# Start-up phase of a hybrid attention kernel: modulation-weight prefetch over two tile pools, Sqrt table warm-up, later weight splitting and later residual stores

A Trainium2 kernel in Tile, reviewed for correctness before it was run.

## The reference

~~~python
import math
import jax, jax.numpy as jnp
from jax import lax
import numpy as np
D_MODEL = 2048
BATCH = 1
SEQ = 512
DEPTH = 2
GRID_W = 64
CTX_LEN = 256
D_MIX = D_MODEL
MLA_V = 128
MLA_NOPE = 128
MLA_ROPE = 64
MLA_W = D_MIX // 2
MLA_HEADS = MLA_W // MLA_V
MLA_Q_RANK = 512
MLA_KV_RANK = 256
MLA_SCALE = (MLA_NOPE + MLA_ROPE) ** -0.5
MLA_QB = 128
LRU_W = D_MIX // 4
LRU_BLOCKS = 8
LRU_BW = LRU_W // LRU_BLOCKS
LRU_CONV = 4
LRU_C = 8.0
RET_HEADS = 4
RET_DH = 128
RET_W = RET_HEADS * RET_DH
RET_CHUNK = 128
RET_K_SCALE = RET_DH ** -0.5
ROPE_BASE = 10000.0
LN_EPS = 1e-5
RMS_EPS = 1e-6
ALPHA = (2 * DEPTH) ** 0.25
BETA = (8 * DEPTH) ** -0.25
SPLITS = (MLA_Q_RANK, MLA_KV_RANK, MLA_ROPE, MLA_W,
          LRU_W, LRU_W,
          RET_W, RET_W, RET_W, RET_W)
MIX_IN = sum(SPLITS)
kernel_name = 'hybrid_mla_rglru_retention_dit'
def layer_norm(x, g=None, b=None):
    xf = x.astype(jnp.float32)
    mu = jnp.mean(xf, axis=-1, keepdims=True)
    var = jnp.mean(jnp.square(xf - mu), axis=-1, keepdims=True)
    y = (xf - mu) * lax.rsqrt(var + LN_EPS)
    if g is not None:
        y = y * g.astype(jnp.float32) + b.astype(jnp.float32)
    return y.astype(x.dtype)
def rms_norm(x, g):
    xf = x.astype(jnp.float32)
    y = xf * lax.rsqrt(jnp.mean(jnp.square(xf), axis=-1, keepdims=True) + RMS_EPS)
    return (y * g.astype(jnp.float32)).astype(x.dtype)
def split_cols(u):
    offsets = np.cumsum(SPLITS)[:-1].tolist()
    return jnp.split(u, offsets, axis=-1)
def ada_mod(cond, w, b):
    m = jax.nn.silu(cond) @ w + b
    return jnp.split(m, 3, axis=-1)
def axial_rope_tables(rows, dim, dtype):
    row = jnp.repeat(jnp.arange(rows, dtype=jnp.float32), GRID_W)
    col = jnp.tile(jnp.arange(GRID_W, dtype=jnp.float32), rows)
    quarter = dim // 4
    inv = ROPE_BASE ** (-jnp.arange(quarter, dtype=jnp.float32) / quarter)
    ang = jnp.stack([row[:, None] * inv, col[:, None] * inv], axis=1)
    return jnp.cos(ang).astype(dtype), jnp.sin(ang).astype(dtype)
def apply_rope(x, cos, sin):
    shp = x.shape
    xr = x.reshape(shp[:-1] + (2, 2, shp[-1] // 4))
    if x.ndim == 4:
        cos, sin = cos[:, None], sin[:, None]
    x1, x2 = xr[..., 0, :], xr[..., 1, :]
    out = jnp.stack([x1 * cos - x2 * sin, x2 * cos + x1 * sin], axis=-2)
    return out.reshape(shp)
def mla_queries(q_lat, g, w_uq):
    B, T, _ = q_lat.shape
    q = (rms_norm(q_lat, g) @ w_uq).reshape(B, T, MLA_HEADS, MLA_NOPE + MLA_ROPE)
    return q[..., :MLA_NOPE], q[..., MLA_NOPE:]
def mla_kv(kv_lat, g, w_ukv):
    B, T, _ = kv_lat.shape
    kv = (rms_norm(kv_lat, g) @ w_ukv).reshape(B, T, MLA_HEADS, MLA_NOPE + MLA_V)
    return kv[..., :MLA_NOPE], kv[..., MLA_NOPE:]
def mla_scores(qn, qr, kn, kr):
    return jnp.einsum('bqhd,bkhd->bhqk', qn, kn) + jnp.einsum('bqhd,bkd->bhqk', qr, kr)
def softmax_attend(s, v):
    p = jax.nn.softmax(s.astype(jnp.float32) * MLA_SCALE, axis=-1).astype(v.dtype)
    return jnp.einsum('bhqk,bkhd->bqhd', p, v)
def mla_latent(qn, qr, kn_all, kr_all, v_all):
    B, T = qn.shape[:2]
    nb = T // MLA_QB
    def to_blocks(a):
        return a.reshape((B, nb, MLA_QB) + a.shape[2:]).swapaxes(0, 1)
    def block(args):
        bqn, bqr = args
        return softmax_attend(mla_scores(bqn, bqr, kn_all, kr_all), v_all)
    o = lax.map(block, (to_blocks(qn), to_blocks(qr)))
    return o.swapaxes(0, 1).reshape(B, T, MLA_W)
def mla_mixer(q_lat, kv_lat, k_rope, gate, q_lat_c, kv_lat_c, k_rope_c, gate_c,
              q_norm_g, kv_norm_g, w_uq, w_ukv, cos, sin, need_ctx_out):
    kn_c, v_c = mla_kv(kv_lat_c, kv_norm_g, w_ukv)
    kn, v = mla_kv(kv_lat, kv_norm_g, w_ukv)
    kr = apply_rope(k_rope, cos, sin)
    qn, qr = mla_queries(q_lat, q_norm_g, w_uq)
    qr = apply_rope(qr, cos, sin)
    kn_all = jnp.concatenate([kn_c, kn], axis=1)
    kr_all = jnp.concatenate([k_rope_c, kr], axis=1)
    v_all = jnp.concatenate([v_c, v], axis=1)
    y = mla_latent(qn, qr, kn_all, kr_all, v_all) * jax.nn.silu(gate)
    yc = None
    if need_ctx_out:
        B, L = q_lat_c.shape[:2]
        qn_c, qr_c = mla_queries(q_lat_c, q_norm_g, w_uq)
        o_c = softmax_attend(mla_scores(qn_c, qr_c, kn_c, k_rope_c), v_c)
        yc = o_c.reshape(B, L, MLA_W) * jax.nn.silu(gate_c)
    return y, yc
def short_conv(x, w, b):
    T = x.shape[1]
    left = LRU_CONV // 2
    xp = jnp.pad(x, ((0, 0), (left, LRU_CONV - 1 - left), (0, 0)))
    return sum(xp[:, k:k + T] * w[k] for k in range(LRU_CONV)) + b
def block_diag(x, w, b):
    B, T, _ = x.shape
    y = jnp.einsum('btgi,gij->btgj', x.reshape(B, T, LRU_BLOCKS, LRU_BW), w)
    return y.reshape(B, T, LRU_W) + b
def rglru_coeffs(x, w_r, b_r, w_i, b_i, lam):
    r = jax.nn.sigmoid(block_diag(x, w_r, b_r))
    i = jax.nn.sigmoid(block_diag(x, w_i, b_i))
    log_a = -LRU_C * r * jax.nn.softplus(-lam)
    a = jnp.exp(log_a)
    return a, jnp.sqrt(-jnp.expm1(2.0 * log_a)) * (i * x)
def _lin_combine(e1, e2):
    a1, b1 = e1
    a2, b2 = e2
    return a1 * a2, a2 * b1 + b2
def linear_scan(a, b, h0, reverse):
    if reverse:
        b = b.at[:, -1].add(a[:, -1] * h0)
    else:
        b = b.at[:, 0].add(a[:, 0] * h0)
    _, h = lax.associative_scan(_lin_combine, (a, b), axis=1, reverse=reverse)
    return h
def rglru_mixer(x_lat, gate, x_ctx, gate_c, conv_w, conv_b, w_r, b_r, w_i, b_i, lam, need_ctx_out):
    xl = short_conv(x_lat, conv_w, conv_b)
    xc = short_conv(x_ctx, conv_w, conv_b)
    outs, outs_c = [], []
    for d, reverse in ((0, False), (1, True)):
        a_c, b_c = rglru_coeffs(xc, w_r[d], b_r[d], w_i[d], b_i[d], lam[d])
        h_c = linear_scan(a_c, b_c, jnp.zeros_like(xc[:, 0]), reverse)
        h_c_last = h_c[:, 0] if reverse else h_c[:, -1]
        a, b = rglru_coeffs(xl, w_r[d], b_r[d], w_i[d], b_i[d], lam[d])
        outs.append(linear_scan(a, b, h_c_last, reverse))
        outs_c.append(h_c)
    y = (outs[0] + outs[1]) * jax.nn.silu(gate)
    yc = (outs_c[0] + outs_c[1]) * jax.nn.silu(gate_c) if need_ctx_out else None
    return y, yc
def retention_dir(q, k, v, log_g, r0, include_diag):
    B, T, H, dk = q.shape
    nc = T // RET_CHUNK
    qc = q.reshape(B, nc, RET_CHUNK, H, dk)
    kc = k.reshape(B, nc, RET_CHUNK, H, dk)
    vc = v.reshape(B, nc, RET_CHUNK, H, v.shape[-1])
    idx = jnp.arange(RET_CHUNK, dtype=jnp.float32)
    diff = idx[:, None] - idx[None, :]
    mask = diff >= 0 if include_diag else diff > 0
    decay = jnp.where(mask[None], jnp.exp(jnp.where(mask, diff, 0.0)[None] * log_g[:, None, None]), 0.0)
    decay = decay.astype(q.dtype)
    s = jnp.einsum('bcqhd,bckhd->bchqk', qc, kc) * decay
    inner = jnp.einsum('bchqk,bckhe->bcqhe', s, vc)
    zeta = jnp.exp((RET_CHUNK - 1 - idx)[:, None] * log_g[None]).astype(q.dtype)
    xi = jnp.exp((idx + 1)[:, None] * log_g[None]).astype(q.dtype)
    g_chunk = jnp.exp(RET_CHUNK * log_g).astype(q.dtype)[:, None, None]
    kv_chunk = jnp.einsum('bckhd,kh,bckhe->bchde', kc, zeta, vc)
    def step(r, kv):
        return g_chunk * r + kv, r
    _, r_prev = lax.scan(step, r0, kv_chunk.swapaxes(0, 1))
    cross = jnp.einsum('bcqhd,qh,cbhde->bcqhe', qc, xi, r_prev)
    return (inner + cross).reshape(B, T, H, v.shape[-1])
def retention_ctx_state(k, v, log_g, reverse):
    L = k.shape[1]
    pos = jnp.arange(L, dtype=jnp.float32)
    expo = pos if reverse else (L - 1 - pos)
    w = jnp.exp(expo[:, None] * log_g[None]).astype(k.dtype)
    return jnp.einsum('blhd,lh,blhe->bhde', k, w, v)
def bidir_retention(q, k, v, log_g, r_f, r_b):
    flip = lambda a: jnp.flip(a, axis=1)
    fwd = retention_dir(q, k, v, log_g[0], r_f, True)
    bwd = flip(retention_dir(flip(q), flip(k), flip(v), log_g[1], r_b, False))
    return fwd + bwd
def head_norm(o):
    B, T = o.shape[:2]
    return layer_norm(o).reshape(B, T, RET_W)
def retention_mixer(q, k, v, gate, q_c, k_c, v_c, gate_c, decay_raw, cos, sin, need_ctx_out):
    log_g = jax.nn.log_sigmoid(decay_raw.astype(jnp.float32))
    heads = lambda a: a.reshape(a.shape[0], a.shape[1], RET_HEADS, RET_DH)
    q = apply_rope(heads(q), cos, sin)
    k = apply_rope(heads(k), cos, sin) * RET_K_SCALE
    v = heads(v)
    kc = heads(k_c) * RET_K_SCALE
    vc = heads(v_c)
    r_f = retention_ctx_state(kc, vc, log_g[0], False)
    r_b = retention_ctx_state(kc, vc, log_g[1], True)
    y = head_norm(bidir_retention(q, k, v, log_g, r_f, r_b)) * jax.nn.silu(gate)
    yc = None
    if need_ctx_out:
        zeros = jnp.zeros_like(r_f)
        yc = head_norm(bidir_retention(heads(q_c), kc, vc, log_g, zeros, zeros)) * jax.nn.silu(gate_c)
    return y, yc
def setup_inputs(seed: int = 0) -> dict:
    key = jax.random.key(seed)
    ks = jax.random.split(key, 22)
    f32 = jnp.float32
    nrm = lambda k, shape, s: jax.random.normal(k, shape, f32) * s
    L = DEPTH
    u = jax.random.uniform(ks[17], (L, 2, LRU_W), f32, 0.9, 0.999)
    a0 = u ** (1.0 / LRU_C)
    lru_lambda = jnp.log(a0) - jnp.log1p(-a0)
    gamma0 = 1.0 - 2.0 ** (-5.0 - jnp.arange(RET_HEADS, dtype=f32))
    ret_decay = jnp.log(gamma0) - jnp.log1p(-gamma0) + nrm(ks[18], (L, 2, RET_HEADS), 0.05)
    return {
        'x': nrm(ks[0], (BATCH, SEQ, D_MODEL), 1.0),
        'c': nrm(ks[1], (BATCH, D_MODEL), 1.0),
        'ctx': nrm(ks[2], (BATCH, CTX_LEN, D_MODEL), 1.0),
        'c_ctx': nrm(ks[3], (D_MODEL,), 1.0),
        'w_ada': nrm(ks[4], (L, D_MODEL, 3 * D_MODEL), 0.5 * D_MODEL ** -0.5),
        'b_ada': nrm(ks[5], (L, 3 * D_MODEL), 0.02),
        'w_in': nrm(ks[6], (L, D_MODEL, MIX_IN), D_MODEL ** -0.5),
        'mla_q_norm_g': 1.0 + nrm(ks[7], (L, MLA_Q_RANK), 0.02),
        'mla_kv_norm_g': 1.0 + nrm(ks[8], (L, MLA_KV_RANK), 0.02),
        'mla_w_uq': nrm(ks[9], (L, MLA_Q_RANK, MLA_HEADS * (MLA_NOPE + MLA_ROPE)), MLA_Q_RANK ** -0.5),
        'mla_w_ukv': nrm(ks[10], (L, MLA_KV_RANK, MLA_HEADS * (MLA_NOPE + MLA_V)), MLA_KV_RANK ** -0.5),
        'lru_conv_w': nrm(ks[11], (L, LRU_CONV, LRU_W), LRU_CONV ** -0.5),
        'lru_conv_b': nrm(ks[12], (L, LRU_W), 0.02),
        'lru_w_r': nrm(ks[13], (L, 2, LRU_BLOCKS, LRU_BW, LRU_BW), LRU_BW ** -0.5),
        'lru_b_r': nrm(ks[14], (L, 2, LRU_W), 0.02),
        'lru_w_i': nrm(ks[15], (L, 2, LRU_BLOCKS, LRU_BW, LRU_BW), LRU_BW ** -0.5),
        'lru_b_i': nrm(ks[16], (L, 2, LRU_W), 0.02),
        'lru_lambda': lru_lambda,
        'ret_decay': ret_decay,
        'w_out': nrm(ks[19], (L, D_MIX, D_MODEL), BETA * D_MIX ** -0.5),
        'ln_g': 1.0 + nrm(ks[20], (L, D_MODEL), 0.02),
        'ln_b': nrm(ks[21], (L, D_MODEL), 0.02),
    }
def reference(x, c, ctx, c_ctx, w_ada, b_ada, w_in, mla_q_norm_g, mla_kv_norm_g, mla_w_uq, mla_w_ukv,
              lru_conv_w, lru_conv_b, lru_w_r, lru_b_r, lru_w_i, lru_b_i, lru_lambda, ret_decay,
              w_out, ln_g, ln_b):
    rows = x.shape[1] // GRID_W
    cos_m, sin_m = axial_rope_tables(rows, MLA_ROPE, x.dtype)
    cos_r, sin_r = axial_rope_tables(rows, RET_DH, x.dtype)
    h = layer_norm(x)
    hc = layer_norm(ctx)
    for l in range(DEPTH):
        need_ctx_out = l < DEPTH - 1
        sh, sc, gt = ada_mod(c, w_ada[l], b_ada[l])
        shc, scc, gtc = ada_mod(c_ctx, w_ada[l], b_ada[l])
        u = split_cols((h * (1.0 + sc[:, None]) + sh[:, None]) @ w_in[l])
        uc = split_cols((hc * (1.0 + scc) + shc) @ w_in[l])
        y_mla, yc_mla = mla_mixer(u[0], u[1], u[2], u[3], uc[0], uc[1], uc[2], uc[3],
                                  mla_q_norm_g[l], mla_kv_norm_g[l], mla_w_uq[l], mla_w_ukv[l],
                                  cos_m, sin_m, need_ctx_out)
        y_lru, yc_lru = rglru_mixer(u[4], u[5], uc[4], uc[5], lru_conv_w[l], lru_conv_b[l],
                                    lru_w_r[l], lru_b_r[l], lru_w_i[l], lru_b_i[l], lru_lambda[l],
                                    need_ctx_out)
        y_ret, yc_ret = retention_mixer(u[6], u[7], u[8], u[9], uc[6], uc[7], uc[8], uc[9],
                                        ret_decay[l], cos_r, sin_r, need_ctx_out)
        y = jnp.concatenate([y_mla, y_lru, y_ret], axis=-1) @ w_out[l]
        h_new = layer_norm(ALPHA * h + gt[:, None] * y, ln_g[l], ln_b[l])
        if need_ctx_out:
            yc = jnp.concatenate([yc_mla, yc_lru, yc_ret], axis=-1) @ w_out[l]
            hc = layer_norm(ALPHA * hc + gtc * yc, ln_g[l], ln_b[l])
        h = h_new
    return h
_drawn_inputs = setup_inputs
def setup_inputs(seed=0):
    import zlib
    import numpy as np
    out = dict(_drawn_inputs(seed))
    spreads = {}
    factors = {'ctx': 3.165,
     'b_ada': 3.589,
     'mla_q_norm_g': 8.0,
     'mla_kv_norm_g': 8.0,
     'mla_w_uq': 8.0,
     'mla_w_ukv': 3.19,
     'lru_conv_b': 5.293,
     'lru_w_r': 3.268,
     'lru_b_r': 21.718,
     'lru_b_i': 8.0,
     'ret_decay': 21.992}
    for name, (base, spread) in spreads.items():
        noise = np.random.default_rng([zlib.crc32(name.encode()), seed]).standard_normal(out[name].shape)
        drawn = base * np.exp(spread * noise) if base else spread * noise
        out[name] = __import__('jax').numpy.asarray(drawn.astype(out[name].dtype))
    for name, factor in factors.items():
        out[name] = (out[name] * factor).astype(out[name].dtype)
    return out
~~~

## The kernel before

This version passed the check below.

Parts that the change does not touch are left out, as marked.

~~~python
import math
from contextlib import ExitStack
import numpy as np
import concourse.bacc as bacc
import concourse.bass as bass
import concourse.tile as tile
from concourse import bass_utils, mybir
from concourse._compat import with_exitstack
F32 = mybir.dt.float32
F32R = mybir.dt.float32r
AF = mybir.ActivationFunctionType
OP = mybir.AluOpType
AX = mybir.AxisListType
P = 128
D = 2048
NK = D // P
DEPTH = 2
T_LAT = 512
T_CTX = 256
GRID_W = 64
ALPHA = (2 * DEPTH) ** 0.25
LN_EPS = 1e-5
RMS_EPS = 1e-6
MLA_SCALE = (128 + 64) ** -0.5
RET_SCALE = 128 ** -0.5
ROPE_BASE = 10000.0
TX = 1408
LATE = 8
EARLY = (5, 6)
SPLIT = 7
POOL = (1, 3, 4, 6, 7)
SLACK = [1.9, 0.3, -0.3, -0.5, 2.5]
AHEAD = 12
KEEP = {"l": 10, "c": 0}
RANK = (2, 1, 0, 3)
ROOM = 1.8
NT = {"l": T_LAT, "c": T_CTX}
OFF = {"l": 0, "c": 512}
YORD = [8, 9, 10, 11, 12, 13, 14, 15, 0, 1, 2, 3, 4, 5, 6, 7]
PAR = {}
# ... lines 41 to 45 left out
NPAR = _n
RET_PERM = np.array([(m // 32) * 64 + b * 32 + m % 32
# ... lines 48 to 69 left out
def hybrid_kernel(ctx: ExitStack, tc: tile.TileContext, a, out_l):
    nc = tc.nc
    ep = ctx.enter_context
    cst = ep(tc.tile_pool(name="cst", bufs=1))
    wst = ep(tc.tile_pool(name="wst", bufs=3))
    whl = ep(tc.tile_pool(name="whl", bufs=5))
    adp = ep(tc.tile_pool(name="adp", bufs=3))
    bigp = ep(tc.tile_pool(name="bigp", bufs=2))
    lp = ep(tc.tile_pool(name="lp", bufs=48))
    cp = ep(tc.tile_pool(name="cp", bufs=50))
    smp = ep(tc.tile_pool(name="smp", bufs=2))
    psA = ep(tc.tile_pool(name="psA", bufs=2, space=bass.MemoryType.PSUM))
    psB = ep(tc.tile_pool(name="psB", bufs=4, space=bass.MemoryType.PSUM))
    dr = ep(tc.tile_pool(name="dr", bufs=1, space=bass.MemoryType.DRAM))
    names = iter(range(10 ** 9))
    def nm(s):
        return f"{s}_{next(names)}"
    def LT(dt=F32):
        return lp.tile([P, 512], dt, name=nm("L"), tag="L")
    def CT(dt=F32):
        return cp.tile([P, 256], dt, name=nm("C"), tag="C")
    def ST(s, dt=F32):
        return LT(dt) if s == "l" else CT(dt)
    def BIG():
        return bigp.tile([P, 1552], F32, name=nm("big"), tag="big")
    def SM(w, tag, bufs=2):
        return smp.tile([P, w], F32, name=nm(tag), tag=tag, bufs=bufs)
# ... lines 97 to 105 left out
    class Engine:
        def __init__(self, ns, fixed, per):
            self.ns, self.fixed, self.per, self.free, self.func = ns, fixed, per, 0.0, None
        def note(self, o, ins, func=None):
            ks = [key(v) for v in ins]
            t = max([clk[0], self.free, touch.get(key(o), 0.0)] + [ready.get(k, 0.0) for k in ks])
            t += self.fixed + self.per * max([elems(o)] + [elems(v) for v in ins])
            if func not in (None, AF.Copy, AF.Identity, AF.Square):
# ... lines 114 to 117 left out
            ready[key(o)] = touch[key(o)] = t + 0.15
            for k in ks:
                touch[k] = max(touch.get(k, 0.0), t)
        def __getattr__(self, name):
# ... lines 122 to 127 left out
    V = Engine(nc.vector, 0.07, 0.00104)
    S = Engine(nc.scalar, 0.1, 0.00085)
    G = Engine(nc.gpsimd, 0.15, 0.0021)
    dma_free = [0.0]
    def fetch(o, i):
        nc.sync.dma_start(o, i)
        dma_free[0] = max(dma_free[0], clk[0]) + elems(o) * 512 / 360e3
        ready[key(o)] = dma_free[0] + 2.2
    act = S.activation
    tt = V.tensor_tensor
    ts = V.tensor_scalar
    stt = V.scalar_tensor_tensor
    def copyA(o, i):
        act(o, i, AF.Copy)
    def psum(pool, w, tag):
        t = pool.tile([P, w], F32, name=nm("p" + tag.lower()), tag=tag)
# ... lines 144 to 178 left out
    class Weights:
        def __init__(self, srcs, packed):
            self.srcs, self.packed, self.n, self.st, self.hl = srcs, packed, 0, {}, {}
        def load(self, i):
            if i < len(self.srcs) and i not in self.st:
                st = wst.tile([P, 1024], F32, name=nm("ws"), tag="ws")
                fetch(st, self.srcs[i])
                self.st[i] = st
        def high(self, i):
            if i < 2 * len(self.srcs) and i not in self.hl:
                self.load(i // 2)
                hi = whl.tile([P, 512], F32R, name=nm("wh"), tag="wh")
                lo = whl.tile([P, 512], F32R, name=nm("wl"), tag="wl", bufs=4)
# ... lines 192 to 198 left out
                self.hl[i] = [hi, lo, src]
        def low(self, i):
            if i in self.hl and self.hl[i][2] is not None:
                hi, lo, src = self.hl[i]
# ... lines 203 to 211 left out
        def prepare(self, i):
            for k in range(5):
                self.high(i + k)
                if k < 4:
                    self.low(i + k)
        def get(self):
            i = self.n
            self.n += 1
            self.prepare(i)
            self.load((i + 5) // 2)
            self.load((i + 7) // 2)
            return self.hl.pop(i)[:2]
    bg, later, lanes = [], [], []
# ... lines 225 to 244 left out
    def resume(lst, t):
        try:
            t[1] = when(next(t[0]))
        except StopIteration:
            lst.remove(t)
# ... lines 250 to 258 left out
        for t in list(bg[:1 if any(t[2] for t in bg[:2]) else 2]):
            for _ in range(4):
                if t in bg and t[1] <= clk[0] and max(V.free, S.free) - clk[0] < (t[3] or SLACK[4 if busy[0] else 0]):
                    resume(bg, t)
        for t in list(lanes):
            if t[1] <= clk[0] and V.free - clk[0] < SLACK[3 if busy[0] else 2 if any(b[2] for b in bg) else 1]:
                resume(lanes, t)
    def flush():
        while later:
            later.pop(0)[1]()
    def run(g):
        while True:
            try:
                next(g)
            except StopIteration as e:
                return e.value
    def drain():
        while bg:
            clk[0] += 0.5
            step()
    def mm3(pss, wa, wb, xs, first, last, pause=None):
        for ps, (xh, xl) in zip(pss, xs):
            mm(ps, wa, xh, start=first, stop=False)
            mm(ps, wa, xl, start=False, stop=False)
        if pause:
            pause()
        for ps, (xh, xl) in zip(pss, xs):
            mm(ps, wb, xh, start=False, stop=last)
    ident = cst.tile([P, P], F32, name="ident")
    fetch(ident, a["ident"])
    cvec = cst.tile([P, NK, 2], F32, name="cvec")
    fetch(cvec, a["cc"])
    par = cst.tile([P, DEPTH, NPAR], F32, name="par")
    fetch(par, a["par"])
    ones = cst.tile([P, P], F32, name="ones")
    V.memset(ones, 1.0 / P)
    one32 = cst.tile([P, 32], F32, name="one32")
    V.memset(one32, 1.0)
    cond = LT().rearrange("p (k c) -> p k c", c=32)
    V.memset(cond, 0.0)
    cond2 = cst.tile([P, NK, 2], F32, name="cond2")
    act(cond2, cvec, AF.Silu)
    V.tensor_copy(cond[:, :, 0:2], cond2)
    lns = cst.tile([P, 1], F32, name="lns")
    V.memset(lns, math.log(RET_SCALE))
    tiny = cst.tile([P, 1], F32, name="tiny")
    V.memset(tiny, 1e-35)
    ada = [cst.tile([P, 48, 2], F32, name=f"ada{l}") for l in range(DEPTH)]
    GB = [cst.tile([P, 2, 2, NK], F32, name=f"gb{l}") for l in range(DEPTH)]
    spt = cst.tile([P, 16 * DEPTH], F32, name="spt")
    def pv(l, k, i, n=1):
        o = PAR[k][0] + i
        return par[:, l, o:o + n]
    class Ada:
        def __init__(self, order):
            self.todo = [(cbs, n, q) for cbs in order for n in range(len(cbs)) for q in range(8)]
            self.w, self.n, self.nl = {}, 0, 0
        def load(self, i, slot):
            while self.nl < min(i, len(self.todo)):
                cbs, n, q = self.todo[self.nl]
                w = slot()
                fetch(w, a["wada"][cbs[n], :, q * 512:(q + 1) * 512])
                self.w[self.nl] = w
                self.nl += 1
        def steps(self, slot, ahead):
            cbs = self.todo[self.n][0]
            ps = PB()
            for n in range(len(cbs)):
                for q in range(0, 8, 2):
                    self.load(self.n + ahead, slot)
                    for g in range(4):
                        w = self.w[self.n + g // 2]
                        mm(ps[32 * g:32 * g + 32, n * 256:n * 256 + 256], cond[:, 2 * q + g, :],
                           w[:, (g % 2) * 256:(g % 2) * 256 + 256], start=(q == 0), stop=(q == 6),
                           tile_position=(0, 32 * g))
                    for _ in range(2):
                        self.w.pop(self.n)
                        self.n += 1
                    self.load(self.n + ahead, slot)
                    yield 0
            ev = LT()
            copyA(ev, ps)
            yield 3
            yield 0
            pt = PB()
            for k in range(2 * len(cbs)):
                transpose(pt[:, k * P:(k + 1) * P], ev[:, k * P:(k + 1) * P])
            yield 0
            for n, cb in enumerate(cbs):
                v = pt[:, n * 256:n * 256 + 256].rearrange("p (k g r) -> p k r g", k=2, g=4)[:, :, 0:2, :]
                o = ada[0][:, 2 * cb:2 * cb + 2, :]
                V.tensor_reduce(o, v, axis=AX.X, op=OP.add)
                tt(o, o, pv(0, "b_ada", 2 * cb, 2).unsqueeze(2).to_broadcast([P, 2, 2]), op=OP.add)
    def ada_rest(blocks):
        todo = [(i, k) for i in range(len(blocks)) for k in range(NK)]
        w = {}
        def load(n):
            if n < len(todo):
                i, k = todo[n]
                w[n] = adp.tile([P, 512], F32, name=nm("aw"), tag="aw")
                fetch(w[n], a["wadb"][i, k])
        for n in range(3):
            load(n)
        yield w[0]
        for i, (l, b) in enumerate(blocks):
            cs = 1 if l == DEPTH - 1 and b >= 8 else 2
            acc = [adp.tile([P, 512], F32, name=nm("acc"), tag=f"acc{c}", bufs=1) for c in range(cs)]
            for k in range(NK):
# ... lines 367 to 374 left out
                del w[n]
                load(n + 3)
                if n + 1 in w:
                    yield w[n + 1]
# ... lines 379 to 381 left out
            for c in range(cs):
                for h in range(2):
                    g = 64 * c + 32 * h
                    mm(ps[g:g + 32, 0:256], one32, acc[c][:, 256 * h:256 * h + 256], start=True, stop=True,
                       tile_position=(0, g), skip_group_check=True)
            yield ps
# ... lines 388 to 408 left out
    def gb_block(l, j, n):
        for i in range(2):
            G = GB[l][:, i, 0, j:j + n]
            B = GB[l][:, i, 1, j:j + n]
# ... lines 413 to 424 left out
    def softplus_neg():
# ... lines 426 to 430 left out
        tt(e3, v, q3, op=OP.min)
        act(e, e, AF.Exp)
        yield e
        ts(s, e, 2.0, None, op0=OP.add)
# ... lines 435 to 444 left out
        ts(q, q, 0.0, None, op0=OP.max)
        tt(spt, q, acc, op=OP.add)
    def rsq(v, w):
        r, t = SM(w, "rsq_r"), SM(w, "rsq_t")
        act(t, v, AF.Sqrt)
        yield t
        V.reciprocal(r, t)
# ... lines 452 to 477 left out
    class Stat:
# ... lines 479 to 484 left out
        def add(self, j, z, shifted=False):
            T = self.T
# ... lines 487 to 492 left out
            if j == 0:
                G.tensor_copy(self.sd, z)
                act(self.qd, z, AF.Square)
                return
            G.tensor_tensor(self.sd, self.sd, z, op=OP.add)
            if j > 1:
                tt(self.qd, self.qd, self.sq, op=OP.add)
            act(self.sq, z, AF.Square)
            if j == NK - 1:
                tt(self.qd, self.qd, self.sq, op=OP.add)
        def finish(self, eps):
# ... lines 504 to 506 left out
            for i in range(2 * n):
                mm(ps[:, i:i + 1], (self.sd, self.qd)[i // n][:, i % n * P:i % n * P + P], one32[:, 0:1],
                   start=i == 0, stop=i == 2 * n - 1, skip_group_check=True)
            s, q = ps[:, 0:n], ps[:, n:2 * n]
# ... lines 511 to 528 left out
    def dram(name, n, w, dt=F32):
        return [dr.tile([P, w], dt, name=f"{name}{i}", tag=f"{name}{i}") for i in range(n)]
    res = {s: dram(f"res_{s}", NK, NT[s]) for s in "lc"}
    yd = {(s, k): dram(f"y{k}_{s}", NK, NT[s]) for s in "lc" for k in "hl"}
    gd = {s: dram(f"g_{s}", 8, NT[s]) for s in "lc"}
    def store(o, i, d=2.0):
        defer(max(ready.get(key(i), 0.0) - clk[0], 0.0) + 0.2, lambda: nc.sync.dma_start(o, i))
    def spill_y(i, s, yh, yl):
        store(yd[s, "h"][i], yh.bitcast(F32))
        store(yd[s, "l"][i], yl.bitcast(F32))
    x = {}
    def xget(s, k):
# ... lines 541 to 544 left out
    def x_high(l, s, j, z):
        i = 0 if s == "l" else 1
        xm, (xh, xl) = ST(s), pair(s)
        if l > 0:
            act(xm, z, AF.Identity, scale=GB[l][:, i, 0, j:j + 1], bias=GB[l][:, i, 1, j:j + 1])
        else:
            ts(xm, z, GB[l][:, i, 0, j:j + 1], GB[l][:, i, 1, j:j + 1], op0=OP.mult, op1=OP.add)
# ... lines 552 to 556 left out
    OUT = [[(m, "lc" if m >= LATE else "l") for m in range(NK)] + [(m, "c") for m in range(LATE)],
           [(m, "l") for m in (*range(NK), *range(NK - SPLIT, NK))]]
    wsrc, packed = [], set()
    for l in range(DEPTH):
        wsrc += [a["wing"][l, j] for j in range(8)]
        tiles = iter(range(len(mtiles(l))))
        for kind, _ in mtiles(l):
            if kind == "mla_kr":
                packed.add(len(wsrc))
                wsrc += [a["wkr"][l]]
            else:
                i = next(tiles)
                wsrc += [a[f"win{l}"][i, b] for b in range(2)]
        wsrc += [a["wmla"][l, i] for i in range(10)]
        wsrc += [a["wout"][l, m, b] for m, _ in OUT[l] for b in range(2)]
    W = Weights(wsrc, packed)
# ... lines 573 to 616 left out
    SHUF = [(i + 16) % 32 for i in range(32)]
    def rope(raw, cs):
        yield raw
        sw, sh = LT(), LT()
        V.stream_shuffle(sh, raw, SHUF)
        G.tensor_tensor(sw, raw, cs[0], op=OP.mult)
# ... lines 623 to 626 left out
    def rope_tables(k):
        t = [cst.tile([P, 512], F32, name=nm("cs"), tag=f"cs{i}") for i in range(2)]
# ... lines 629 to 635 left out
    PAD = {"l": 0, "c": 516}
# ... lines 637 to 646 left out
    def lru(l, j, pad, gate, segs):
        st = LT()
        fetch(st, a["gw"][l, j])
        yield pad
# ... lines 651 to 664 left out
        HALF = [slice(0, 64), slice(64, 128)]
# ... lines 666 to 675 left out
        for d in range(2):
# ... lines 677 to 686 left out
            for gi, bias in ((0, "b_r"), (1, "b_i")):
                for s in "lc":
                    g[d, gi, s] = ST(s)
                    for b in range(2):
                        o = HALF[b ^ gi]
                        act(g[d, gi, s][HALF[b]], pss[b, s][o], AF.Sigmoid, bias=pv(l, bias, 4 * d + j)[o])
                yield
            give(3)
        aa, hs = {}, {}
        k8 = []
        for d in range(2):
            k8.append(SM(3, "k8"))
            for i, f in enumerate((-8.0, -16.0, 8.0)):
                ts(k8[d][:, i:i + 1], spt[:, 16 * l + 4 * d + j:16 * l + 4 * d + j + 1], f, None, op0=OP.mult)
        old = None
        for d, s in ((0, "c"), (0, "l"), (1, "c"), (1, "l"), (None, None)):
            new = None
            if s:
                r, i = g[d, 0, s], g[d, 1, s]
                aa[d, s], e2 = ST(s), ST(s)
                G.tensor_tensor(i, i, xc[s], op=OP.mult)
                act(e2, r, AF.Exp, scale=k8[d][:, 1:2])
                act(aa[d, s], r, AF.Exp, scale=k8[d][:, 0:1])
                act(r, r, AF.Tanh, scale=k8[d][:, 2:3])
                new = e2, r
            if old:
# ... lines 713 to 715 left out
        for d in range(2):
            for s in "cl":
                yield g[d, 0, s]
                act(g[d, 0, s], g[d, 0, s], AF.Sqrt, bias=tiny)
        for d in range(2):
            for s in "cl":
# ... lines 722 to 742 left out
    def silu_tiles(pss):
        r = {}
        for s, ps in pss.items():
            r[s] = ST(s)
            act(r[s], ps, AF.Silu)
        return r
    def raw_tiles(pss):
# ... lines 750 to 754 left out
    def ret_decay(l, h):
        t, u = BIG(), BIG()
        fetch(t[:, :TX], a["xtab"])
        yield t
        nf, nb = (spt[:, 16 * l + 8 + 4 * d + h:16 * l + 9 + 4 * d + h] for d in range(2))
        k = SM(1, "k_ret")
        ts(k, nf, -1.0, None, op0=OP.mult)
# ... lines 762 to 764 left out
        yield t
        act(t[:, :TX], t[:, :TX], AF.Exp, bias=lns)
        yield t
        return t
    def ret_qk_evac(pss):
        r = {}
        for s, ps in pss.items():
            if s == "l":
                r[s] = LT()
                copyA(r[s], ps)
            else:
# ... lines 776 to 795 left out
    def ret_head(l, h, q, k, v, gate, segs):
# ... lines 797 to 799 left out
        T = yield from ret_decay(l, h)
        while not ("ok" in q and "ok" in k and "ok" in v):
            yield 0.6
        for s in segs:
# ... lines 804 to 814 left out
            def pv_out(last):
                i, p, v = pend.pop(0)
                for a, b in ((0, 0), (0, 1), (1, 0)):
                    mm(po[:, :n], v[a], p[b], start=(i == 0 and a + b == 0), stop=(last and a == 1))
            for i, (ks, kt, dec) in enumerate(keys):
                ps = PB()
                c = slice(kt * P, (kt + 1) * P)
                (kh, kl), (qh, ql) = k[ks], q[s]
                mm(ps[:, :n], kh[:, c], qh, start=True, stop=False)
                mm(ps[:, :n], kh[:, c], ql, start=False, stop=False)
                mm(ps[:, :n], kl[:, c], qh, start=False, stop=True)
                pt = ST(s)
                if dec is None:
                    o1, o2 = 640 + 256 - 128 * kt, 640 - 512 - 128 * kt
                    dec = LT()
                    G.tensor_tensor(dec, T[:, o1:o1 + n], T[:, o2:o2 + n], op=OP.add)
                yield ps, dec
# ... lines 832 to 838 left out
                G.tensor_tensor(p[1], pt, p[0].bitcast(F32), op=OP.subtract)
                pend.append((i, p, [t[:, c] for t in v[ks]]))
            yield pend[0][1][1]
            pv_out(True)
# ... lines 843 to 880 left out
    def rms(l, gname, raw, out):
        n = len(raw)
        for s in raw[0]:
            b = BIG()
            acc, sq = b[:, 0:NT[s]], b[:, 512:512 + NT[s]]
            act(acc, raw[0][s], AF.Square)
            for j in range(1, n):
                act(sq, raw[j][s], AF.Square)
                G.tensor_tensor(acc, acc, sq, op=OP.add)
                yield acc
# ... lines 891 to 923 left out
    KEYS = [("l", 0), ("l", 1), ("l", 2), ("l", 3), ("c", 0), ("c", 1)]
    class Attention:
        def __init__(self, l, qn, kvn, kr, cs, qsegs, yl):
# ... lines 927 to 929 left out
            for pr in range(4):
                for i in range(2):
                    for s in qsegs:
                        share = {}
                        self.units += [Unit(self, pr, i, s, hf, share, yl if pr == 3 else None)
                                       for hf in range(NT[s] // 256)]
            self.steps = [(pr, n) for pr in range(4) for n in range(8)]
            self.iS, self.iT, self.iV = (0, 0), (0, 0), 0
            self.a = 2
            self.posts, self.count = [], iter(range(10 ** 9))
        def after(self, t, g, urgent=False):
            self.posts.append((not urgent, t, next(self.count), g))
        def poll(self):
            while True:
# ... lines 944 to 949 left out
                try:
                    t = when(next(p[3]))
                except StopIteration:
                    continue
# ... lines 954 to 1000 left out
        def options(self):
# ... lines 1002 to 1013 left out
            if n < len(self.units) and banks[0] > 0 and len(self.units[n].normal) == 2:
                r.append((max(fb, *self.units[n].normal), RANK[1], self.turn))
            if self.iV < len(self.units) and banks[0] > 0:
                t = self.units[self.iV].complete()
                if t:
                    r.append((max(fb, t), RANK[2], self.values))
            if self.steps:
                pr, n = self.steps[0]
                if pr < 2 or self.iV >= (pr - 1) * len(self.units) // 4:
                    if (self.a if n < 5 else banks[0]) > 0:
# ... lines 1024 to 1031 left out
        def scores_both(self):
# ... lines 1033 to 1035 left out
            self.iS = (n + 1, 0)
        def turn(self):
            n, kp = self.iT
            banks[0] -= 1
            self.units[n].turn(kp)
            self.iT = (n, kp + 1) if kp + 1 < self.units[n].parts() else (n + 1, 0)
        def values(self):
# ... lines 1043 to 1045 left out
        def fill(self):
            self.project(*self.steps.pop(0))
        def go(self, wait):
            self.poll()
# ... lines 1050 to 1061 left out
    class Unit:
# ... lines 1063 to 1069 left out
        def prepared(self):
            ks = [self.i, 3 + self.i, ("r", self.i)]
            if any(k not in self.o for k in ks):
                return None
            kn, q, qr = (self.o[k] for k in ks)
            return max(when([v for s in self.ksegs for v in kn[s]]), when(q[self.s]), when(qr[self.s]))
        def begin(self):
# ... lines 1077 to 1092 left out
        def softmax_both(self, ps):
            sm = smp.tile([P, 6], F32, name=nm("softc"), tag="softc", bufs=2)
# ... lines 1095 to 1097 left out
            for qi in range(2):
                act(pp[qi], ps[:, qi * 256:(qi + 1) * 256], AF.Exp, bias=sm[:, qi:qi + 1],
                    accum_out=sm[:, 2 + qi:3 + qi])
            give(1)
# ... lines 1102 to 1106 left out
        def scores(self, qi):
# ... lines 1108 to 1113 left out
            for n, (w, r) in enumerate(((q[0][:, c], 0), (q[0][:, c], 1), (q[1][:, c], 0))):
                for ks in self.ksegs:
                    mm(ps[:, off[ks]:off[ks] + NT[ks]], w, kn[ks][r], start=(n == 0), stop=False)
            for n in range(2):
                for ks in self.ksegs:
                    mm(ps[:, off[ks]:off[ks] + NT[ks]], qr[:, c], kr[ks][n], start=False, stop=(n == 1))
            self.at.after(ready[key(ps)], self.softmax(ps, qi), True)
        def softmax(self, ps, qi):
            nkey = len(self.keys) * P
            sc = ps[:, :nkey]
            sm = smp.tile([P, 4], F32, name=nm("soft"), tag="soft", bufs=4)
            V.tensor_reduce(sm[:, 0:1], sc, axis=AX.X, op=OP.max, negate=True)
            yield sm
            pp = self.P[:, qi * 768:qi * 768 + nkey]
            act(pp, sc, AF.Exp, bias=sm[:, 0:1], accum_out=sm[:, 2:3])
            self.at.a += 1
            yield pp
            V.reciprocal(sm[:, 3:4], sm[:, 2:3])
            ts(pp, pp, sm[:, 3:4], None, op0=OP.mult)
            self.normal.append(when(pp))
        def turn(self, kp):
            pt = PB()
            for kk in range(2):
# ... lines 1137 to 1146 left out
        def complete(self):
            vs = [(ks, kt // 2) for ks, kt in self.keys[::2]]
            if len(self.pt) < self.parts() or any(v not in self.o for v in vs):
                return None
            return max(when(list(self.pt[kp])) for kp in self.pt) or 1e-9
        def values(self):
            po = PB()[:, :256]
            for kp in range(self.parts()):
                self.at.poll()
                ph, pl = self.pt.pop(kp)
                for kk in range(2):
                    ks, kt = self.keys[2 * kp + kk]
                    vh, vl = self.o[ks, kt // 2]
                    vc = slice((kt % 2) * 256 + self.i * P, (kt % 2) * 256 + (self.i + 1) * P)
                    pc = slice(kk * 256, (kk + 1) * 256)
# ... lines 1162 to 1192 left out
    def out_proj(l, y, stats):
# ... lines 1194 to 1200 left out
        def finish():
            ms = range(NK - SPLIT, NK)
            z = [z for _, z in zs["l"]] + [ST("l") for _ in ms]
            for m in ms:
                fetch(z[m], res["l"][m])
            halved.update(v.tensor.name for v in (*z, stats["l"].sd, stats["l"].sq))
            parts = [stats["l"].part(c) for c in (slice(0, T_CTX), slice(T_CTX, T_LAT))]
# ... lines 1208 to 1231 left out
        def scaled(m, z):
            zg[m] = CT()
            act(zg[m], z[:, T_CTX:], AF.Copy, scale=pv(l, "ln_g", m))
        def close(l, z, stat, zg):
            zl = z[NK - 1][:, T_CTX:]
            n = stat.T // P
            act(stat.sq, zl, AF.Square)
            scaled(NK - 1, z[NK - 1])
            free = [v for t in (PA(),) for v in (t[:, 0:512], t[:, 512:1024])] + [PB() for _ in range(3)]
# ... lines 1241 to 1254 left out
            def total(q, v, first):
                for t in range(n):
                    mm(st[:, 2 * t + q:2 * t + q + 1], v[:, t * P:(t + 1) * P], one32[:, 0:1],
                       start=first and q == 0 and t == 0, stop=not first, skip_group_check=True)
            total(0, stat.sd, True)
# ... lines 1260 to 1276 left out
            hl = smp.tile([P, n, 2, 3], F32R, name=nm("hl"), tag="hl", bufs=1)
# ... lines 1278 to 1287 left out
            for i, u in enumerate(units):
# ... lines 1289 to 1291 left out
                for c in range(2):
                    mm(bank[u][:, c * 256:c * 256 + 256], lhs[:, t * P:(t + 1) * P], gbr[2 * q + c],
                       start=False, stop=c == 1, skip_group_check=True)
                o = LT()
                if i % 2:
                    act(o, bank[u], AF.Identity, scale=r[:, t:t + 1])
                else:
                    ts(o, bank[u], r[:, t:t + 1], None, op0=OP.mult)
# ... lines 1300 to 1314 left out
        for m, segs in OUT[l]:
# ... lines 1316 to 1320 left out
            for s in segs:
                fetch(z[s], res[s][m])
            ps = project(xs, segs)
            for s in segs:
                i = 0 if s == "l" else 1
                stt(z[s], ps[s], ada[l][:, 32 + m, i:i + 1], z[s], op0=OP.mult, op1=OP.add)
                zs[s].append((m, z[s]))
                if len(zs[s]) == 1:
                    held.append((s, z[s]))
                else:
                    stats[s].add(len(zs[s]) - 1, z[s])
                if last:
                    for n, v in zs[s][:-1] if len(zs[s]) == 2 else zs[s][-1:] if len(zs[s]) > 2 else ():
                        scaled(n, v)
                    if len(zs[s]) == 2:
                        scaled(m, z[s])
                if len(zs[s]) == NK:
                    spawn(norm_task(l, s, [z for _, z in sorted(zs[s], key=lambda t: t[0])], stats[s]), s == "l")
    def norm_task(l, s, zs, stat, c=slice(0, T_LAT)):
        yield from stat.finish(LN_EPS / ALPHA ** 2)
        last = l == DEPTH - 1
        while not last and ("gb", l + 1) not in done:
            yield 0.5
        h = {}
        for m in range(NK + 2):
            if m < NK:
                stat.norm(zs[m], last and m % 8 in POOL)
                yield
            if 0 < m <= NK:
                z = zs[m - 1]
                yield z
                if not last:
                    h[m - 1] = x_high(l + 1, s, m - 1, z)
                if last or s == "l":
                    o = z if last else ST(s)
                    act(o, z, AF.Identity, bias=pv(l, "ln_b", m - 1), scale=pv(l, "ln_g", m - 1))
                    store(out_l[0].rearrange("(m p t) -> m p t", m=NK, p=P)[m - 1] if last else res[s][m - 1], o, 0 if last else 2)
            if m > 1 and not last:
                yield h[m - 2][1]
                x_low(s, m - 2, *h.pop(m - 2))
                yield
    ep(tc.manual_schedule())
    AD = Ada([(8 + j, j) for j in range(8)])
    z0 = {"l": [], "c": []}
    stats, acc = {}, {}
    for j in range(NK):
        for s, src in (("l", a["xT"]), ("c", a["cT"])):
            z = ST(s)
            fetch(z, src[j])
            z0[s].append(z)
    AD.load(8, LT)
    W.load(0)
    AD.load(16, LT)
    W.load(1)
    W.load(2)
    for s in "lc":
        b = BIG()
        stats[s] = Stat(NT[s], [LT() for _ in range(4)], (b[:, 0:512], b[:, 512:1024]))
        ps = PB()
        mm(ps[:, :NT[s]], ones, z0[s][0], start=True, stop=True)
        copyA(stats[s].s, ps[:, :NT[s]])
    for s in "lc":
        acc[s] = PB()
    for j in range(NK + 1):
        for i, s in enumerate("lc"):
            T, st = NT[s], stats[s]
            if j < NK:
                z = z0[s][j]
                tt(z, z, st.s, op=OP.subtract)
                act((st.sq, st.qd)[j % 2], z, AF.Square)
                g = 64 * ((j + i) % 2)
                mm(acc[s][g:g + 32, :T], one32, z, start=(j < 2), stop=(j >= NK - 2), tile_position=(0, g),
                   skip_group_check=True)
            if j > 0:
                g = 64 * ((j - 1 + i) % 2) + 32
                mm(acc[s][g:g + 32, :T], one32, (st.sq, st.qd)[(j - 1) % 2], start=(j < 3), stop=(j >= NK - 1),
                   tile_position=(0, g), skip_group_check=True)
    for s in "lc":
        copyA(stats[s].sd, acc[s][:, :NT[s]])
    mu, v, t = SM(6, "st_mu6", 1), SM(6, "st_v6", 1), SM(6, "st_t6", 1)
    cols = {"l": slice(0, 4), "c": slice(4, 6)}
    for s in "lc":
        fold2(stats[s].sd, NT[s], (mu[:, cols[s]], v[:, cols[s]]))
    ts(mu, mu, 1.0 / (D * 32), None, op0=OP.mult)
    ts(v, v, 1.0 / (D * 32), LN_EPS, op0=OP.mult, op1=OP.add)
    tt(t, mu, mu, op=OP.mult)
    tt(v, v, t, op=OP.subtract)
    for n in range(2):
        W.high(n)
        W.low(n)
    ad = AD.steps(LT, 20)
    fin = rsq(v, 6)
    next(fin)
    for _ in range(5):
        next(ad)
    rstd = run(fin)
    tt(mu, mu, rstd, op=OP.mult)
    for s in "lc":
        pr, pm = spread(rstd[:, cols[s]], NT[s] // P), spread(mu[:, cols[s]], NT[s] // P)
        copyA(stats[s].r, pr[:, :NT[s]])
        copyA(stats[s].m, pm[:, :NT[s]])
        next(ad)
    pl_, pc_ = [PA(), PA()], [PB(), PB()]
    xps = [{"l": pl_[j // 2][:, (j % 2) * 512:(j % 2) * 512 + 512],
            "c": pc_[j // 2][:, (j % 2) * 256:(j % 2) * 256 + 256]} for j in range(4)]
    def first_norm(j2):
        for k in (2 * j2, 2 * j2 + 1):
            for s in "lc":
                stats[s].norm(z0[s][k], j2 > 1)
    def first(j2):
        gb_block(0, 2 * j2, 2)
        ks = [(s, k) for k in (2 * j2, 2 * j2 + 1) for s in "lc"]
        h = [x_high(0, s, k, z0[s][k]) for s, k in ks]
        for (s, k), v in zip(ks, h):
            x_low(s, k, *v)
            if k < KEEP[s]:
                store(res[s][k], z0[s][k], 0)
    def group(xps, j2, segs, pause=lambda: None):
        for k in (2 * j2, 2 * j2 + 1):
            wh, wl = W.get()
            for j in range(4):
                c = slice(j * P, (j + 1) * P)
                xs = {s: xget(s, k) for s in segs}
                for s in segs:
                    st_ = k == 0 and (s == "l" or j % 2 == 0)
                    mm(xps[j][s], wh[:, c], xs[s][0], start=st_, stop=False, skip_group_check=True)
                    mm(xps[j][s], wh[:, c], xs[s][1], start=False, stop=False, skip_group_check=True)
                for s in segs:
                    mm(xps[j][s], wl[:, c], xs[s][0], start=False, stop=k == NK - 1, skip_group_check=True)
                pause()
                step()
    first_norm(0)
    for _ in ad:
        pass
    first(0)
    for j2 in range(8):
        ad = AD.steps(LT, AHEAD) if j2 < 7 else iter(())
        if j2 < 7:
            first_norm(j2 + 1)
        for _ in range(8 if j2 else 6):
            next(ad, None)
        todo = [j2 + 1] if j2 < 7 else []
        def pause():
            if todo and next(ad, None) is None:
                first(todo.pop())
        group(xps, j2, "lc", pause)
        while todo:
            pause()
    for k in range(NK):
        for s in "lc":
            if k >= KEEP[s]:
                store(res[s][k], z0[s][k], 0)
    spawn(softplus_neg(), True)
    lanes.append([ada_rest([(0, 8 + b) for b in range(4)] + [(1, b) for b in range(12)]), 0.0])
    for l in range(DEPTH):
        last = l == DEPTH - 1
        qsegs = "l" if last else "lc"
        def proj(segs):
            return project(xget, segs)
        def mla_gates(js, products=lambda: proj(qsegs)):
            for j in js:
                g = silu_tiles(products())
                for s in qsegs:
                    store(gd[s][j], g[s])
        pads = []
        if l == 0:
            for j2 in range(2):
                b = BIG()
                for jj in range(2):
                    pads.append(b[:, 776 * jj:776 * jj + 776])
                    lru_pad(xps[2 * j2 + jj], pads[-1], "av"[jj])
        gates = []
        for j in range(4):
            gates.append({})
            if l == 0:
                spawn(lru(l, j, pads[j], gates[j], qsegs), True)
        if l == 0:
            for j in range(4):
                gates[j].update(silu_tiles(proj(qsegs)))
        else:
            pa = [PA(), PA()]
            gps = [{"l": pa[j // 2][:, (j % 2) * 512:(j % 2) * 512 + 512]} for j in range(4)]
            for j2 in range(8):
                group(gps, j2, "l")
            for j in range(4):
                gates[j].update(silu_tiles(gps[j]))
            mla_gates([0], lambda: project_bank(xget))
            for j in range(4):
                if j % 2 == 0:
                    b = BIG()
# ... lines 1511 to 1546 left out
        while at.iS[0] < len(at.units) or at.a < 2:
            if not at.go(True):
                step()
            if not loaded and not at.steps and at.iV > 3 * len(at.units) // 4:
                loaded = True
                spawn(reload())
# ... lines 1553 to 1577 left out
def rope_table(dim):
# ... lines 1579 to 1582 left out
    col = np.tile(np.arange(GRID_W, dtype=np.float32), rows)
# ... lines 1584 to 1588 left out
def host_arrays(x, c, ctx, c_ctx, w_ada, b_ada, w_in, mla_q_norm_g, mla_kv_norm_g, mla_w_uq, mla_w_ukv,
                lru_conv_w, lru_conv_b, lru_w_r, lru_b_r, lru_w_i, lru_b_i, lru_lambda, ret_decay,
                w_out, ln_g, ln_b):
    L = DEPTH
# ... lines 1593 to 1596 left out
    A = {}
# ... lines 1598 to 1640 left out
def build(arrays):
    nc = bacc.Bacc("TRN2", target_bir_lowering=False, num_devices=1)
    a = {k: nc.dram_tensor(k, v.shape, mybir.dt.from_np(v.dtype), kind="ExternalInput").ap() for k, v in arrays.items()}
    o = nc.dram_tensor("out", (2, D * T_CTX), F32, kind="ExternalOutput").ap()
    with tile.TileContext(nc) as tc:
        hybrid_kernel(tc, a, o)
    nc.finalize()
    return nc
def kernel(**inputs):
    arrays = host_arrays(**inputs)
    nc = build(arrays)
    res = bass_utils.run_bass_kernel_spmd(nc, [arrays], core_ids=[0])
    o = np.asarray(res.results[0]["out"])
    return np.ascontiguousarray(np.concatenate([o[0].reshape(D, T_CTX).T, o[1].reshape(T_CTX, D)]))[None]
~~~

## The change

The change shortens the opening of the kernel, from the input statistics to the first projection. Every fourth adaLN weight tile is placed in the otherwise idle `aw` slots of `adp`, which leaves more `L` slots for activations. An early Sqrt activation pulls the table load off the critical path, and the first weight splits move behind the statistics. Residual stores are held back by one group, and fewer modulation steps run before the first projection group.

~~~diff
--- before.py
+++ after.py
@@ -305,8 +305,9 @@
     V.memset(tiny, 1e-35)
     ada = [cst.tile([P, 48, 2], F32, name=f"ada{l}") for l in range(DEPTH)]
     GB = [cst.tile([P, 2, 2, NK], F32, name=f"gb{l}") for l in range(DEPTH)]
     spt = cst.tile([P, 16 * DEPTH], F32, name="spt")
+    act(spt[:, 0:1], one32[:, 0:1], AF.Sqrt)
     def pv(l, k, i, n=1):
         o = PAR[k][0] + i
         return par[:, l, o:o + n]
     class Ada:
@@ -1367,11 +1368,14 @@
         for s, src in (("l", a["xT"]), ("c", a["cT"])):
             z = ST(s)
             fetch(z, src[j])
             z0[s].append(z)
-    AD.load(8, LT)
+    turn = iter(range(10 ** 9))
+    def slot():
+        return LT() if next(turn) % 4 else adp.tile([P, 512], F32, name=nm("aw"), tag="aw")
+    AD.load(10, slot)
     W.load(0)
-    AD.load(16, LT)
+    AD.load(16, slot)
     W.load(1)
     W.load(2)
     for s in "lc":
         b = BIG()
@@ -1404,12 +1408,9 @@
     ts(mu, mu, 1.0 / (D * 32), None, op0=OP.mult)
     ts(v, v, 1.0 / (D * 32), LN_EPS, op0=OP.mult, op1=OP.add)
     tt(t, mu, mu, op=OP.mult)
     tt(v, v, t, op=OP.subtract)
-    for n in range(2):
-        W.high(n)
-        W.low(n)
-    ad = AD.steps(LT, 20)
+    ad = AD.steps(slot, 20)
     fin = rsq(v, 6)
     next(fin)
     for _ in range(5):
         next(ad)
@@ -1419,23 +1420,28 @@
         pr, pm = spread(rstd[:, cols[s]], NT[s] // P), spread(mu[:, cols[s]], NT[s] // P)
         copyA(stats[s].r, pr[:, :NT[s]])
         copyA(stats[s].m, pm[:, :NT[s]])
         next(ad)
+    for n in range(2):
+        W.high(n)
+        W.low(n)
     pl_, pc_ = [PA(), PA()], [PB(), PB()]
     xps = [{"l": pl_[j // 2][:, (j % 2) * 512:(j % 2) * 512 + 512],
             "c": pc_[j // 2][:, (j % 2) * 256:(j % 2) * 256 + 256]} for j in range(4)]
     def first_norm(j2):
         for k in (2 * j2, 2 * j2 + 1):
             for s in "lc":
                 stats[s].norm(z0[s][k], j2 > 1)
+    kept = []
     def first(j2):
         gb_block(0, 2 * j2, 2)
         ks = [(s, k) for k in (2 * j2, 2 * j2 + 1) for s in "lc"]
         h = [x_high(0, s, k, z0[s][k]) for s, k in ks]
         for (s, k), v in zip(ks, h):
             x_low(s, k, *v)
-            if k < KEEP[s]:
-                store(res[s][k], z0[s][k], 0)
+        for s, k in kept:
+            store(res[s][k], z0[s][k], 0)
+        kept[:] = [(s, k) for s, k in ks if k < KEEP[s]]
     def group(xps, j2, segs, pause=lambda: None):
         for k in (2 * j2, 2 * j2 + 1):
             wh, wl = W.get()
             for j in range(4):
@@ -1453,12 +1459,12 @@
     for _ in ad:
         pass
     first(0)
     for j2 in range(8):
-        ad = AD.steps(LT, AHEAD) if j2 < 7 else iter(())
+        ad = AD.steps(slot, AHEAD) if j2 < 7 else iter(())
         if j2 < 7:
             first_norm(j2 + 1)
-        for _ in range(8 if j2 else 6):
+        for _ in range(8 if j2 else 3):
             next(ad, None)
         todo = [j2 + 1] if j2 < 7 else []
         def pause():
             if todo and next(ad, None) is None:
~~~

## The check

The check is the build for the chip, then a run in the instruction-level simulator with its race detector on. The run must end, and the outputs must be finite and agree with the reference within bounds. The ways it can end:

A. it passes
B. a data race: two accesses to the same memory (SBUF, PSUM or DRAM) that nothing orders, a PSUM bank conflict among them
C. a semaphore race: a wait that different increments can meet, or an increment or clear that is not ordered with a wait and can change what the wait sees
D. deadlock or hang: instructions wait on each other for ever, whether the build finds the cycle, the simulator stops, or the run times out
E. NaN or inf turns up in an output or on the way
F. wrong values: finite, but they differ from the reference by more than the check allows
G. a read of memory that was never written or still holds another tile's data, or an access out of bounds
H. the build refuses the kernel: no space, an operand or instruction that the hardware rules do not allow, or a check of the builder such as low-precision accumulation
I. the chip stops the program with an error

## The review, before the run

**Arithmetic.** No operand, scale or accumulation flag changes. `cond`, the `start`/`stop` flags and `tile_position` in `Ada.steps` are untouched, and an `aw` tile has the same shape and dtype as an `L` tile.

**`spt` warm-up.** `act(spt[:, 0:1], one32[:, 0:1], AF.Sqrt)` reads `one32` after its memset. `softplus_neg` later overwrites all of `spt` with `tt(spt, q, acc, op=OP.add)`, and Tile orders the two writes. Safe.

**Residual stores.** `kept` holds the pairs with `k < KEEP[s]` and the next `first` emits them. The last non-empty list is l 8 and 9 from `first(4)`, which `first(5)` emits. Indices 10 to 15 and all of c go out after the loop. Nothing is lost. The longer life costs two `L` slots while three move to `aw`.

**Generator counts.** `range(8 if j2 else 3)` leaves five matmul yields and three tail yields. The eight `pause()` calls of `group` consume those, and `while todo: pause()` then runs `first(1)`. Safe.

**PSUM.** The modulation step still needs one bank for `ps` and one for `pt` beside the two `pc_` banks, which makes four `psB` slots. Safe.

**`W` order.** `W.high(0)` and `W.high(1)` need only `W.load(0)`, which is queued before modulation tile 10. The move is harmless.

**`aw` slots, steady state.** With `AHEAD = 12`, any twelve consecutive tiles hold exactly three `aw` tiles. Each load follows the matmuls that free the slot, so three buffers are just enough.

**`aw` slots, prologue.** This place deserves the least trust.

- `next(turn) % 4` sends tiles 0, 4, 8, 12 and 16 to `aw`, and `adp` has `bufs=3`.
- `AD.load(10, slot)` takes all three slots with tiles 0, 4 and 8.
- `AD.load(16, slot)` then asks for tile 12. Its slot comes free only after the last matmul on tile 0, which is traced much later, in the first `next(ad)`.
- `AD.steps(slot, 20)` goes further: it asks for tile 16 before the matmul on tile 4 is traced.

A stalled DMA alone need not be fatal, so the question is whether PE can reach tile 0 while tile 12 waits.

1. All fetches go through `nc.sync`. If `tc.manual_schedule()` keeps traced order per engine, tiles 13, 14 and 15 sit behind tile 12.
2. Those three are `L` tiles. Tile gives slots of one tag in the order of first writes.
3. The next `L` tiles to be written are the two `stats[s].s`, by `copyA(stats[s].s, ps[:, :NT[s]])`. They must wait for tiles 13 to 15.
4. `tt(z, z, st.s, op=OP.subtract)` needs `st.s`, and the `acc` matmuls need that `z`.
5. PE issues the `acc` matmuls before the modulation matmul on tile 0. That matmul frees the slot tile 12 wants.

The loop closes: tile 12, then 13 to 15, then `stats.s`, then the statistics matmuls, then tile 0, then tile 12. If the manual schedule is one global traced order, the fourth `aw` request already finds no slot. The old prologue put every tile in `L`, where 48 buffers covered the demand.

The other pools agree with traced-order accounting: `wh`, `wl` and `ws` are sized exactly to it, and `give` and `self.at.a += 1` return PSUM slots when the evacuation is emitted. The escape is a scheduler that lets tiles 13 to 15 overtake tile 12, or that does not hold `stats.s` behind them. The waits would then be acyclic, because modulation matmuls need only tiles at least four behind the blocked one.

**Races and unwritten reads.** Tile generates the waits, and no hand-written semaphore is involved.

Chances: A 0.36, B 0.01, C 0.01, D 0.55, E 0.01, F 0.01, G 0.02, H 0.03, I 0.00.

Forecast: D

## The result

The version deadlocked.

~~~text
DeadlockException: Deadlock detected!
Tile aw_46_316 (needed by I-317, InstDMACopy from kernel.py::133) is waiting for a slot of tag 'aw' of pool 'adp' (bufs=3); all of that tag's slots are held by aw_33_290, aw_37_298, aw_41_306.
If the tiles on a line above must be live at the same time, raise bufs= for their tag or give some of them another tag.
  line 1657, in kernel: nc = build(arrays)
  line 1651, in build: with tile.TileContext(nc) as tc:
~~~

## The repair

A later version passed the same check. Against the failing version:

~~~diff
--- before.py
+++ after.py
@@ -1365,19 +1365,19 @@
     z0 = {"l": [], "c": []}
     stats, acc = {}, {}
     for j in range(NK):
         for s, src in (("l", a["xT"]), ("c", a["cT"])):
             z = ST(s)
             fetch(z, src[j])
             z0[s].append(z)
     turn = iter(range(10 ** 9))
     def slot():
-        return LT() if next(turn) % 4 else adp.tile([P, 512], F32, name=nm("aw"), tag="aw")
+        return LT() if next(turn) % 6 else adp.tile([P, 512], F32, name=nm("aw"), tag="aw")
     AD.load(10, slot)
     W.load(0)
     AD.load(16, slot)
     W.load(1)
     W.load(2)
     for s in "lc":
         b = BIG()
         stats[s] = Stat(NT[s], [LT() for _ in range(4)], (b[:, 0:512], b[:, 512:1024]))
         ps = PB()
@@ -1425,28 +1425,26 @@
         W.high(n)
         W.low(n)
     pl_, pc_ = [PA(), PA()], [PB(), PB()]
     xps = [{"l": pl_[j // 2][:, (j % 2) * 512:(j % 2) * 512 + 512],
             "c": pc_[j // 2][:, (j % 2) * 256:(j % 2) * 256 + 256]} for j in range(4)]
     def first_norm(j2):
         for k in (2 * j2, 2 * j2 + 1):
             for s in "lc":
                 stats[s].norm(z0[s][k], j2 > 1)
-    kept = []
     def first(j2):
         gb_block(0, 2 * j2, 2)
         ks = [(s, k) for k in (2 * j2, 2 * j2 + 1) for s in "lc"]
         h = [x_high(0, s, k, z0[s][k]) for s, k in ks]
         for (s, k), v in zip(ks, h):
             x_low(s, k, *v)
-        for s, k in kept:
-            store(res[s][k], z0[s][k], 0)
-        kept[:] = [(s, k) for s, k in ks if k < KEEP[s]]
+            if k < KEEP[s]:
+                store(res[s][k], z0[s][k], 0)
     def group(xps, j2, segs, pause=lambda: None):
         for k in (2 * j2, 2 * j2 + 1):
             wh, wl = W.get()
             for j in range(4):
                 c = slice(j * P, (j + 1) * P)
                 xs = {s: xget(s, k) for s in segs}
                 for s in segs:
                     st_ = k == 0 and (s == "l" or j % 2 == 0)
                     mm(xps[j][s], wh[:, c], xs[s][0], start=st_, stop=False, skip_group_check=True)
~~~

## Which parts matter

Each of these was run through the same check:

- only the part of the repair at lines 1374 to 1374 (from `return LT() if next(turn) % 4 else adp.tile([P, 512], F32, name=nm("aw`) of the failing version: passed the check
- only the part of the repair at lines 1441 to 1443 (from `for s, k in kept:`) of the failing version: deadlocked, as before

## Why

**The lines.** The fault is `return LT() if next(turn) % 4 else adp.tile([P, 512], F32, name=nm("aw"), tag="aw")`, used in the two prologue loads. `next(turn)` yields 0, 1, 2 and so on, so modulation tiles 0, 4, 8 and 12 all go to tag `aw`. `adp` has `bufs=3`.

**Which tiles the message names.** `nm` numbers tiles in code order.

- `cond = LT()` takes 0 and the 32 `z0` tiles take 1 to 32, so tile 0 is `aw_33`.
- Tiles 4 and 8 are `aw_37` and `aw_41`, and tile 9 is number 42.
- `W.load(0)` takes 43, tiles 10 and 11 take 44 and 45, and tile 12 is `aw_46`.

These are exactly the three holders and the waiter in the tool text.

**Code order.** The holders come first, in `AD.load(10, slot)`. The waiter, tile 12, comes next, in `AD.load(16, slot)`. After it come tiles 13 to 15, then the `Stat` set-up, then the statistics matmuls into `acc`. Only then does the first `next(ad)` issue the matmuls on tile 0, and they are what releases the first `aw` slot.

**The cycle.**

- Tile 12 waits for the matmuls on tile 0.
- Tiles 13 to 15 are `L` tiles fetched behind tile 12 on `nc.sync`.
- `copyA(stats[s].s, ps[:, :NT[s]])` first-writes later `L` tiles, if `s` is among the four `LT()` tiles passed to `Stat`, and tiles of one tag are first written in code order. It therefore waits for tiles 13 to 15.
- `tt(z, z, st.s, op=OP.subtract)` waits for that copy, and the `acc` matmuls wait for the subtraction.
- On TensorE those matmuls stand before the matmuls on tile 0, which closes the loop.

`L` itself is not short. `cond`, sixteen `z0` tiles, twelve modulation tiles and eight `Stat` tiles make 37 of 48.

**The repair.** Changing `% 4` to `% 6` is the cure, and that line alone passed. Tiles 0, 6 and 12 now take the three slots, so everything up to tile 15 has a slot and the statistics can run.

The fourth request is tile 18. It is made by `self.load(self.n + ahead, slot)` in the first `next(ad)`, still just before the matmuls on tile 0 in code order. Nothing those matmuls need stands behind it, so the wait resolves. This removes the cycle rather than silencing the tool.

That run also rules out the simpler account, in which any fourth `aw` request traced before a release is fatal.

**Unrelated lines.** Removing `kept` alone still deadlocked, and the `% 6` line passed with `kept` in place. The Sqrt warm-up, the moved `W.high`/`W.low`, `AD.load(10, slot)` and the 3 in `range(8 if j2 else 3)` all remain in the version that passed.

**Not settled.** The message names the waiter and the holders but not the middle of the cycle. Those links are read from the code and from Tile's ordering rule. They also rest on `nc.sync` keeping code order under `tc.manual_schedule()` and on `stats[s].s` being an `L` tile; the constructor of `Stat` is among the lines left out. Raising `bufs` of `adp` to 4 should also let tile 12 through, but this was not run; one more `aw` slot takes 2 KiB per partition, and whether that fits is not shown.

## On a chip

No program reaches the chip, because the exception is raised during the build, at the `with tile.TileContext(nc) as tc:` line. The Trainium skill, page "Debugging Trainium Hangs", lists an unsatisfiable set of dependencies or semaphore waits as a cause of kernel hangs. Whether a chip would hang here was not run.

## The review in hindsight

The review forecast D and named the right tile. The deciding step was this: "`AD.load(16, slot)` then asks for tile 12. Its slot comes free only after the last matmul on tile 0, which is traced much later, in the first `next(ad)`." It then did not stop at a late release. It followed tiles 13 to 15, the `L` order, `stats.s` and the statistics matmuls back to tile 0, and that chain fits every run shown.

Two side remarks were weaker. "If the manual schedule is one global traced order, the fourth `aw` request already finds no slot" offered a second route. The version that passed makes its fourth request, tile 18, before the matmuls on tile 0 in code order, so that route is not what decides.

"`AD.steps(slot, 20)` goes further" is right as a count, but that request does not decide the outcome. No first write that the matmuls on tiles 0 and 4 need stands behind it, so on its own it closes no cycle. Step 2 of the review, that slots of one tag go in the order of first writes, already spoke against the second of its two escapes; it left the first open, that tiles 13 to 15 overtake tile 12.

## What to carry to other kernels

When a prefetch is moved to a smaller pool, count the requests made before the first release in code order, in the prologue as well as the steady state. If a request exceeds `bufs`, list what stands behind it on the same DMA queue and which tags those tiles use. Where the queue and the engines keep code order, the wait is fatal when the releasing instruction, or anything its engine issues before it, depends on anything in that list, including another tile of a tag in that list that is first written later. Here a fourth request at tile 12 deadlocked, while a fourth request at tile 18, past the statistics, passed.
